# A change to a kernel

A Trainium2 kernel in Tile. Each change is traced through the code before it is run; then its result is given, and at the end why.

## The inputs

From the reference program:

~~~python
D_MODEL = 2048
BATCH = 1
SEQ = 256
DEPTH = 1
CHUNK = 64
N_META = 16
Q_BLOCK = 128
EPS = 1e-6
D_SSM = D_MODEL // 2
SSM_GROUP = 16
N_SSM_GROUPS = D_SSM // SSM_GROUP
SSM_STATE = 64
DT_MIN = 1e-3
DT_MAX = 1e-1
MLA_HEADS = 8
QK_NOPE = 128
QK_ROPE = 64
V_HEAD = 128
Q_LORA = 512
KV_LORA = 256
D_ATTN = MLA_HEADS * V_HEAD
ROPE_BASE = 10000.0
D_MIX = D_SSM + D_ATTN
D_IN = D_SSM + Q_LORA + KV_LORA + QK_ROPE
D_FF = 5504
CONV_W = 3
kernel_name = "hybrid_s5_mla_convffn_block"
_first_inputs = setup_inputs
_narrow_inputs = setup_inputs
~~~

The reference program's inputs, by name, type and shape:

~~~text
x: float32 [1, 256, 2048]
meta_tokens: float32 [16, 2048]
mix_norm: float32 [1, 2048]
w_in: float32 [1, 2048, 1856]
lam_re: float32 [1, 64, 64]
lam_im: float32 [1, 64, 64]
log_dt: float32 [1, 64]
b_re: float32 [1, 64, 64, 16]
b_im: float32 [1, 64, 64, 16]
c_re: float32 [1, 64, 16, 64]
c_im: float32 [1, 64, 16, 64]
d_skip: float32 [1, 1024]
w_glu: float32 [1, 1024, 1024]
b_glu: float32 [1, 1024]
q_a_norm: float32 [1, 512]
w_q_b: float32 [1, 512, 1536]
kv_a_norm: float32 [1, 256]
w_kv_b: float32 [1, 256, 2048]
out_norm_ssm: float32 [1, 1024]
out_norm_attn: float32 [1, 1024]
w_out: float32 [1, 2048, 2048]
ffn_norm: float32 [1, 2048]
w_up: float32 [1, 2048, 11008]
conv_w: float32 [1, 3, 5504]
conv_b: float32 [1, 5504]
w_down: float32 [1, 5504, 2048]
final_norm: float32 [2048]
~~~

## The kernel

This version passes the check below. Parts that the changes do not touch are left out, as marked.

~~~python
import math
import numpy as np
import concourse.bass as bass
import concourse.tile as tile
from concourse import mybir
from concourse.masks import make_identity
F32 = mybir.dt.float32
F32R = mybir.dt.float32r
BF16 = mybir.dt.bfloat16
I32 = mybir.dt.int32
AF = mybir.ActivationFunctionType
ALU = mybir.AluOpType
AX = mybir.AxisListType
PSUM = bass.MemoryType.PSUM
P = 128
RAW_BUFS = 4
SPLIT_BUFS = 3
D = 2048
KT = D // P
SEQ = 256
META = 16
L = SEQ + META
T0 = META - 2
TG = L - T0
DS = 1024
ST = DS // P
QL = 512
KVL = 256
H = 8
NOPE = 128
ROPE = 64
VH = 128
FF = 5504
FT = FF // P
EPS = 1e-6
SCALE = 1.0 / math.sqrt(NOPE + ROPE)
NEG = -1.0e30
G = 64
C = 16
NQ = G // 2
Q = 4
NJ = L // Q
VEC = {}
# ... lines 44 to 48 left out
NV = _o
TWO_PI_A = 6.28125
TWO_PI_B = float((np.array([2 * math.pi - TWO_PI_A], np.float32).view(np.uint32) & np.uint32(0xFFFFF000)).view(np.float32)[0])
TWO_PI_C = float(np.float32(2 * math.pi - TWO_PI_A - TWO_PI_B))
MAGIC = 12582912.0
LN2_A = 0.693359375
LN2_B = math.log(2.0) - LN2_A
CB = 8
class Stream:
    def __init__(self, nc, pool, src):
        self.nc, self.pool, self.src = nc, pool, src
        self.total = src.shape[0]
        self.loaded, self.split, self.left, self.n, self.first = [], [], [], 0, True
        self.done, self.half = 0, 28
    def load(self):
        n = self.n
        self.n += 1
        raw = self.pool.tile([P, CB, P], F32, name=f"raw{n}", tag="raw", bufs=RAW_BUFS)
        for i in range(2 if n == 0 else 1):
            part = slice(4 * i, 4 * i + 4) if n == 0 else slice(0, CB)
            dma = self.nc.sync.dma_start(out=raw[:, part].rearrange("p a b -> p (a b)"),
                                         in_=self.src[n][:, part.start * P:part.stop * P])
            self.last = dma.ins
        self.loaded.append(raw)
    def ahead(self, n):
        nc = self.nc
        while len(self.split) < n:
# ... lines 76 to 80 left out
            wh = self.pool.tile([P, CB, P], F32R, name="wh", tag="wh", bufs=SPLIT_BUFS)
            wl = self.pool.tile([P, CB, P], F32R, name="wl", tag="wl", bufs=SPLIT_BUFS)
# ... lines 83 to 97 left out
    def chunk(self):
        self.ahead(1)
        self.done += 1
        return self.split.pop(0)
    def blocks(self, n):
        k = 0
        while k < n:
            if not self.left:
                wh, wl = self.chunk()
                self.left = [(wh[:, i], wl[:, i]) for i in range(CB)]
                self.ahead(self.look)
            m = min(len(self.left), n - k)
            part, self.left = self.left[:m], self.left[m:]
            yield k, part
            k += m
            self.tick(0.33 * m)
    def gemm(self, ps, xs, start=True, stop=True):
        pe, n = self.nc.tensor, len(xs)
        for k, part in self.blocks(n):
            for i, (wh, wl) in enumerate(part):
                xh, xl = xs[k + i]
                pe.matmul(ps, lhsT=wh, rhs=xh, start=start and k + i == 0, stop=False)
                pe.matmul(ps, lhsT=wh, rhs=xl, start=False, stop=False)
            for i, (wh, wl) in enumerate(part):
                pe.matmul(ps, lhsT=wl, rhs=xs[k + i][0], start=False, stop=stop and k + i == n - 1)
    def gemm_half(self, ps, xs):
        pe = self.nc.tensor
        assert self.done == self.half and not self.left
        both = self.chunk()
        self.ahead(self.look)
        for k, x in enumerate(xs):
            for i, x_ in enumerate(x):
                pe.matmul(ps, lhsT=both[k // CB][:, k % CB], rhs=x_,
                          start=k + i == 0, stop=k + i == len(xs))
            self.tick(0.23)
    def gemm_wide(self, ps, xs):
        pe, n = self.nc.tensor, len(xs)
        def heads(k, part):
            for i, (wh, wl) in enumerate(part):
                pe.matmul(ps, lhsT=wh, rhs=xs[k + i], start=k + i == 0, stop=k + i == n - 1)
        def tails(k, part):
            for i, (wh, wl) in enumerate(part):
                pe.matmul(ps[:, 0], lhsT=wl, rhs=xs[k + i][:, 0], start=False, stop=False)
        for k, part in self.blocks(n):
            for f in (heads, tails) if k == 0 else (tails, heads):
                f(k, part)
def body(tc, nc, A, out, dbg=None):
    from contextlib import ExitStack, nullcontext
    v, s, pe, gp = nc.vector, nc.scalar, nc.tensor, nc.gpsimd
    def dump(name, ap):
        if dbg and name in dbg:
            nc.sync.dma_start(out=dbg[name], in_=ap)
    with ExitStack() as top:
        const = top.enter_context(tc.tile_pool(name="const", bufs=1))
        wpool = top.enter_context(tc.tile_pool(name="wpool", bufs=1))
        pmm = top.enter_context(tc.tile_pool(name="pmm", bufs=1, space=PSUM))
        W = Stream(nc, wpool, A["w_stream"])
        def ps_mm(name):
            return pmm.tile([P, 512], F32, name=name, tag="mm", bufs=2)
        def ps_ax(name, tag="sc"):
            return pmm.tile([P, 512], F32, name=name, tag=tag, bufs=2)
        vec = const.tile([P, NV], F32, name="vec")
        hT = const.tile([P, KT, L], F32, name="hT")
        prm = const.tile([P, 3, NQ], F32, name="prm")
        Bp = const.tile([P, 2, NQ, C], F32, name="Bp", tag="Bp")
        Cp = const.tile([P, 2, NQ, C], F32, name="Cp")
        dsk = const.tile([P, NQ], F32, name="dsk")
        rot = const.tile([P, 2, L], F32, name="rot")
        own = const.tile([32, 2], F32, name="own")
        def load(dst, src):
            nc.sync.dma_start(out=dst, in_=src)
        def load_h(k0, k1):
            load(hT[:, k0:k1, :], A["hT"][:, k0:k1, :])
# ... lines 171 to 182 left out
        W.load()
        def col(name, k):
            o = VEC[name] + k
            return vec[:, o:o + 1]
        ones = const.tile([P, P], F32, name="ones")
        v.memset(ones, 1.0)
        wm = ps_ax("warm")
        for _ in range(11):
            pe.matmul(wm[:, 0:P], lhsT=ones, rhs=ones, start=True, stop=True)
        ident = const.tile([P, P], F32, name="ident")
        make_identity(nc, ident)
        mq = const.tile([1, P], BF16, name="mq")
        gp.memset(mq, 0.0)
        gp.memset(mq[:, 0:64], 1.0)
        mneg = const.tile([1, 64], BF16, name="mneg")
        gp.memset(mneg, NEG)
        chains = []
        def tick(us):
            for c in list(chains):
                c[1] -= us
                while c[1] <= 0 and c in chains:
                    more = next(c[0], None)
                    if more is None:
                        chains.remove(c)
                    else:
                        c[1] += more
        def start(chain, us=0.0):
            chains.append([chain, us])
        def drain():
            while chains:
                tick(1.0)
        W.tick, W.look = tick, 0
        def rstd_cols(acc, n, width, nt, name, by_root=False):
# ... lines 216 to 220 left out
            def tiny(i, dt=F32):
                return const.tile([P, 4], dt, name=f"{i}_{name}", tag=f"rs_{i}", bufs=2)[0:nt, 0:nb]
# ... lines 223 to 238 left out
        def rstd(acc, n, width, nt, name, got, wait=5.0, urgent=False):
            r = const.tile([P, L], F32, name=f"r_{name}", tag="rs_r", bufs=2)[:, :width]
            got.append(r)
            with tc.high_priority() if urgent else nullcontext():
                y = rstd_cols(acc, n, width, nt, name)
            yield wait
            with tc.high_priority() if urgent else nullcontext():
                ps = ps_ax(f"pb_{name}")
                for b in range(width // nt):
                    pe.matmul(ps[:, b * nt:(b + 1) * nt], lhsT=y[:, b:b + 1].to_broadcast([nt, P]),
                              rhs=ident[0:nt, 0:nt], start=True, stop=True)
                s.copy(out=r, in_=ps[:, :width])
        def preload(func, after):
            d = const.tile([1, 1], F32, name="tbl", tag="tbl")
            s.activation(out=d, in_=after, func=func)
        def square_add(acc, x, width, first, eng=v):
            sq = const.tile([P, L], F32, name="sq", tag="sq", bufs=2)[:, :width]
            s.activation(out=acc if first else sq, in_=x, func=AF.Square)
            if not first:
                eng.tensor_tensor(out=acc, in0=acc, in1=sq, op=ALU.add)
        MUL, ADD, SUB = ALU.mult, ALU.add, ALU.subtract
        def tt(o, a, b, op):
            v.tensor_tensor(out=o, in0=a, in1=b, op=op)
        mix = top.enter_context(ExitStack())
        s5x = ExitStack()
        s5 = s5x.enter_context(tc.tile_pool(name="s5", bufs=1))
        att = mix.enter_context(tc.tile_pool(name="att", bufs=1, side="right"))
        hgx = ExitStack()
        hgp = hgx.enter_context(tc.tile_pool(name="hg", bufs=1, side="right"))
        hgh = hgp.tile([P, KT, L], F32R, name="hgh")
        hgl = hgp.tile([P, KT, L], F32R, name="hgl")
        u = s5.tile([P, ST, L], F32, name="u", tag="u_nat")
        u4 = s5.tile([P, NQ, NJ], F32, name="u4", tag="u4")
        acc = const.tile([P, L], F32, name="ss_h", tag="ss", bufs=2)
# ... lines 273 to 285 left out
        got = []
        start(rstd(acc, D, L, 68, "h", got, 10.0, True), 4.0)
        def z_tile(m, ps):
            c0 = T0 if 8 <= m < 12 else 0
            (W.gemm if m < 14 else W.gemm_half)(ps[:, :L - c0],
                                                [(hgh[:, k, c0:], hgl[:, k, c0:]) for k in range(KT)])
            return ps
        first.append(z_tile(4, ps_ax("pz4", "py")))
        for t_, src in ((Bp, "ssm_b"), (Cp, "ssm_c")):
# ... lines 295 to 300 left out
        load(own, A["own"])
        drain()
        r0 = got[0]
        def small(name):
            return s5.tile([P, NQ], F32, name=name)
        def exp_exact(o, x, tag):
# ... lines 307 to 316 left out
            ki = s5.tile([P, NQ], I32, name=f"ki{tag}")
# ... lines 318 to 325 left out
        n_, sn, cs = small("n_"), small("sn"), small("cs")
        v.tensor_scalar(out=n_, in0=ai, scalar1=1.0 / (2 * math.pi), scalar2=MAGIC, op0=MUL, op1=ADD)
        v.tensor_scalar(out=n_, in0=n_, scalar1=MAGIC, scalar2=None, op0=SUB)
        for c_ in (TWO_PI_A, TWO_PI_B, TWO_PI_C):
# ... lines 330 to 337 left out
        pw = s5.tile([P, 2, NQ, 5], F32, name="pw")
# ... lines 339 to 353 left out
        A4, A8, A16 = (s5.tile([P, 2, 2, NQ], F32, name=n) for n in ("A4", "A8", "A16"))
        gp.tensor_copy(out=A4[:, 0, 0], in_=pw[:, 0, :, 4])
        gp.tensor_copy(out=A4[:, 1, 0], in_=pw[:, 1, :, 4])
# ... lines 357 to 382 left out
        Bb = s5.tile([P, 2, NQ, C], F32, name="Bb")
        t1 = s5.tile([P, NQ, C], F32, name="t1", tag="T0")
# ... lines 385 to 393 left out
        dump("Bb", Bb)
        dump("pw", pw)
        Xs = [s5.tile([P, 4, 2, 4, 2, C], F32, name=f"X{i}", tag=f"xy{3 * i}") for i in range(2)]
        for X in Xs:
            gp.memset(X[0:64, :, :, :, 1, :], 0.0)
            gp.memset(X[64:128, :, :, :, 0, :], 0.0)
        S = s5.tile([P, NJ, 2, NQ], F32, name="S", tag="S")
        lins = [s5.tile([P, 2, 4, P], F32, name=f"lin{i}", tag=f"xy{i + 1}") for i in range(2)]
        def gtt(o, a, b, op):
            gp.tensor_tensor(out=o, in0=a, in1=b, op=op)
        def products(a, bb, qs, n, mul=gtt):
            ar_, ai_ = (x.unsqueeze(3).to_broadcast([P, 4, n, C]) for x in a)
            br_, bi_ = (bb[:, c_, qs].unsqueeze(2).to_broadcast([P, 4, n, C]) for c_ in range(2))
            w_ = "U" if mul is tt else "T"
            T = [s5.tile([P, 4, n, C], F32, name=w_, tag=f"{w_}{i}") for i in range(4)]
            mul(T[0], br_, ar_, MUL)
            mul(T[1], bi_, ai_, MUL)
            mul(T[2], br_, ai_, MUL)
            mul(T[3], bi_, ar_, MUL)
            return T
        def ssm_spread(t0, n):
            for qd in range(4):
                for i in range(4):
                    src = u[32 * qd:32 * qd + 32, t0:t0 + n, i:L:Q]
                    dst = u4[32 * i:32 * i + 32, 4 * t0 + qd:4 * (t0 + n):4, :]
                    if (qd + i) % 2:
                        v.tensor_copy(out=dst, in_=src)
                    else:
                        s.copy(out=dst, in_=src)
        def ssm_in(b):
            qs = slice(4 * b, 4 * b + 4)
            f, X = (tt if b % 2 else gtt), Xs[b % 2]
            T = products([pw[:, c_, qs, 3::-1] for c_ in range(2)], Bb, qs, 4, f)
            for g2 in range(2):
                h_ = slice(64 * g2, 64 * g2 + 64)
                f(X[h_, :, 0, :, g2, :], T[0][h_], T[1][h_], SUB)
                f(X[h_, :, 1, :, g2, :], T[2][h_], T[3][h_], ADD)
            lin = lins[b % 2]
            for c_ in range(2):
                pt = ps_ax(f"ptx{b}_{c_}", "pt")
                for q in range(4):
                    pe.transpose(pt[:, q * P:(q + 1) * P], X[:, q, c_].rearrange("p i g c -> p (i g c)"), ident)
                s.copy(out=lin[:, c_].rearrange("p q n -> p (q n)"), in_=pt)
            for c_ in range(2):
                ps = ps_ax(f"psin{b}_{c_}", "py")
                for q in range(4):
                    pe.matmul(ps[:, q * NJ:(q + 1) * NJ], lhsT=lin[:, c_, q, :], rhs=u4[:, 4 * b + q, :],
                              start=True, stop=True)
                s.copy(out=S[:, :, c_, qs].rearrange("p j q -> p q j"),
                       in_=ps[:, :4 * NJ].rearrange("p (q j) -> p q j", q=4))
            R = s5.tile([P, 2, NJ // 2, 2, 4], F32, name="R", tag=f"Yd{b % 2}")
            for step, a_ in ((2, A4), (4, A8)):
                n = NJ // step
                T = [R[:, r, :n] for r in range(2)]
                to = S[:, step - 1::step, :, qs]
                for r in range(2):
                    f(T[r], S[:, step // 2 - 1::step, :, qs],
                      a_[:, r, :, qs].unsqueeze(1).to_broadcast([P, n, 2, 4]), MUL)
                f(to, to, T[0], ADD)
                f(to, to, T[1][:, :, ::-1], ADD)
        def rotate(dst, src, c0, w_):
            sw = att.tile([P, L], F32, name="sw", tag="sw", bufs=2)[:, :w_]
            for blk in range(4):
                a_, b_ = 32 * blk, 32 * (blk ^ 1)
                s.copy(out=sw[b_:b_ + 32], in_=src[a_:a_ + 32])
            tt(sw, sw, rot[:, 1, c0:c0 + w_], MUL)
            tt(dst, src, rot[:, 0, c0:c0 + w_], MUL)
            tt(dst, dst, sw, ADD)
        def norm_split(acc, src, n, width, feat, gname, hi, lo, tag, pace=0.0):
            got = []
            yield from rstd(acc, feat, width, 68 if width == L else 86, tag, got)
            r_ = got[0]
            for k in range(n):
                with tc.issue_after(W.last_lo) if pace else nullcontext():
                    v.scalar_tensor_tensor(out=src[:, k], in0=src[:, k], scalar=col(gname, k), in1=r_,
                                           op0=MUL, op1=MUL)
                s.copy(out=hi[:, k], in_=src[:, k])
                tt(lo[:, k], src[:, k], hi[:, k].bitcast(F32), SUB)
                if pace:
                    yield pace
        def new_acc(tag, width):
            return const.tile([P, L], F32, name=f"ss_{tag}", tag="ss", bufs=2)[:, :width]
        W.look = SPLIT_BUFS - 1
        qa = att.tile([P, 4, TG], F32, name="qa", tag="qa")
        kva = att.tile([P, 2, L], F32, name="kva", tag="kva")
        kr = att.tile([P, L], F32, name="kr")
        qahl = att.tile([P, 2, 4, TG], F32R, name="qahl", tag="yb")
        qah, qal = qahl[:, 0], qahl[:, 1]
        kvhl = att.tile([P, 2, 2, L], F32R, name="kvhl", tag="kvhl")
        kvh, kvl = kvhl[:, 0], kvhl[:, 1]
        for m in range(15):
# ... lines 485 to 488 left out
            tt(dst, ps[:, :w_], r0[:, c0:], MUL)
            if m == 14:
                sw = att.tile([P, L], F32, name="sw", tag="sw", bufs=2)
# ... lines 492 to 503 left out
            if m in (3, 5, 7):
                ssm_spread(*{3: (0, 4), 5: (4, 2), 7: (6, 2)}[m])
            for b in {6: (0,), 7: (1, 2), 8: (3, 4), 9: (5, 6), 10: (7,)}.get(m, ()):
                ssm_in(b)
        dump("u", u)
        dump("qa", qa)
        dump("kva", kva)
        dump("S", S)
        hgx.close()
        late = mix.enter_context(tc.tile_pool(name="late", bufs=1, side="right", reuse_waits="tile"))
        krt = late.tile([P, L], F32, name="krt", tag="p_", bufs=2)
        rotate(krt, kr, 0, L)
        krr = att.tile([P, 2, L], F32, name="krr", tag="kva")
# ... lines 517 to 519 left out
        def ps_any(i):
            return ps_ax("pqkv", ("pt", "py")[i // 2 % 2]) if i // 2 % 3 else ps_mm("pqkv")
        qn = late.tile([P, H, TG], F32, name="qn", tag="n1")
        qr = att.tile([P, 4, TG], F32, name="qr", tag="qa")
        kn = late.tile([P, H, L], F32, name="kn", tag="n2")
# ... lines 525 to 540 left out
        pm = late.tile([2, H, META], F32, name="pm")
        mx8 = late.tile([2, H], F32, name="mx8")
# ... lines 543 to 550 left out
        KB = ((0, 72), (72, 72), (144, 128))
        V = late.tile([P, 3, H * VH], F32, name="V", tag="V")
        for b, (t0, n) in enumerate(KB):
# ... lines 554 to 562 left out
        dump("qn", qn)
        dump("qr", qr)
        dump("kn", kn)
        dump("krr", krt)
        dump("V0", V[0:72, 0])
        Yall = [s5.tile([P, 2, 4, 2, 5, C], F32, name=f"Yall{i}", tag=f"xy{i}") for i in range(4)]
        for b in range(8):
            qs = slice(4 * b, 4 * b + 4)
            Yb = Yall[b // 2][:, b % 2]
            T = products([pw[:, c_, qs, :] for c_ in range(2)], Cp, qs, 5)
            gtt(Yb[:, :, 0], T[0], T[1], ADD)
            gtt(Yb[:, :, 1], T[3], T[2], SUB)
        yb = att.tile([P, H, TG], F32, name="yb", tag="yb")
        pmz = att.tile([2, H, P], F32, name="pmz", tag="kvhl")
        gp.memset(pmz, 0.0)
        tt(pmz[:, :, 0:META], pm, mx8.unsqueeze(2).to_broadcast([2, H, META]), MUL)
        BL = ((0, 144, 80, 2), (144, 272, 208, 130))
        prob, pTs, pys = {}, {}, {}
        def scores(h):
# ... lines 582 to 587 left out
            st = late.tile([P, 3, 2], F32, name="st", tag="st", bufs=3)
            p_ = late.tile([P, 416], F32, name="p_", tag="p_", bufs=2)
# ... lines 590 to 603 left out
        def turn(h):
            p_ = prob.pop(h)
            pt1, py = ps_ax(f"pt{h}", "pt"), ps_ax(f"py{h}", "py")
            for kb in range(2):
                for b in range(2):
                    pe.transpose(pt1[0:72, 256 * kb + P * b:256 * kb + P * b + P],
                                 p_[:, BL[b][0] + 72 * kb:BL[b][0] + 72 * kb + 72], ident)
            pe.transpose(py[:, 382:510], p_[:, 288:416], ident)
            pe.matmul(py[:, 510:512], lhsT=pmz[:, h, :], rhs=ident[0:2, 0:2], start=True, stop=True)
            pT = late.tile([P, 642], F32, name="pT", tag="pT", bufs=2)
            s.copy(out=pT[0:72, 130:642], in_=pt1[0:72])
            v.tensor_copy(out=pT[:, 0:130], in_=py[:, 382:512])
            pTs[h], pys[h] = pT, py
        def values(h):
            pT, py = pTs.pop(h), pys.pop(h)
            hs = slice(h * VH, (h + 1) * VH)
            pe.matmul(py[:, 0:TG], lhsT=V[0:72, 0, hs], rhs=pT[0:72, P:P + TG], start=True, stop=False)
            pe.matmul(py[:, 2:TG], lhsT=V[0:72, 1, hs], rhs=pT[0:72, P + TG:], start=False, stop=False)
            pe.matmul(py[:, P + 2:TG], lhsT=V[:, 2, hs], rhs=pT[:, 0:P], start=False, stop=True)
            s.copy(out=yb[:, h], in_=py[:, 0:TG])
            square_add(yacc, yb[:, h], TG, h == 0)
            if h == H - 1:
                preload(AF.Gelu_apprx_tanh, yb[0:1, h, 0:1])
# ... lines 627 to 634 left out
        dump("yb", yb)
        ybh = late.tile([P, H, TG], F32R, name="ybh", tag="n1")
        ybl = late.tile([P, H, TG], F32R, name="ybl", tag="n2")
        start(norm_split(yacc, yb, H, TG, DS, "oattn", ybh, ybl, "yb", 1.5), 3.0)
        def fill(mul, tag, lo, hi, step, a_):
            n, h_ = len(range(lo, hi, step)), step // 2
            T = [s5.tile([P, 4, 2, NQ], F32, name="T", tag=f"{tag}{i}")[:, :n] for i in range(2)]
            E = S[:, lo:hi:step]
            for r in range(2):
                mul(T[r], S[:, lo - h_:hi - h_:step], a_[:, r].unsqueeze(1).to_broadcast([P, n, 2, NQ]), MUL)
            mul(E, E, T[0], ADD)
            mul(E, E, T[1][:, :, ::-1], ADD)
        fill(gtt, "T", 2, 3, 2, A4)
        for n in range(1, NJ // 4):
            j = 4 * n + 3
            pr_ = s5.tile([P, 2, 2, NQ], F32, name="pr_", tag="pr_", bufs=2)
# ... lines 651 to 656 left out
        dump("Hs", S)
        y4 = s5.tile([P, NQ, NJ], F32, name="y4", tag="u_nat")
        for b in range(8):
            qs = slice(4 * b, 4 * b + 4)
            tt(y4[:, qs], u4[:, qs], dsk[:, qs].unsqueeze(2).to_broadcast([P, 4, NJ]), MUL)
        Yd = [s5.tile([P, 4, 2, 4, 2, C], F32, name=f"Yd{i}", tag=f"Yd{i}") for i in range(2)]
        lit = s5.tile([P, 2, 4, P], F32, name="lit")
        BB = const.tile([P, 2, 4, 2, 2, C], F32, name="BB", tag="Bp")
        for i in range(2):
            gp.memset(Yd[i][0:64, :, :, :, 1, :], 0.0)
            gp.memset(Yd[i][64:128, :, :, :, 0, :], 0.0)
        gp.memset(BB[0:64, :, :, :, 1, :], 0.0)
        gp.memset(BB[64:128, :, :, :, 0, :], 0.0)
        gp.memset(lit, 0.0)
        g = late.tile([P, ST, L], F32, name="g", tag="V")
        def kernel_block(b):
            qs = slice(4 * b, 4 * b + 4)
            Yb, Yo, li, Bd = Yall[b // 2][:, b % 2], Yd[b % 2], lit[:, b % 2], BB[:, b % 2]
            for g2 in range(2):
                h_ = slice(64 * g2, 64 * g2 + 64)
                for c_ in range(2):
                    gp.tensor_copy(out=Bd[h_, :, c_, g2, :], in_=Bb[h_, c_, qs, :])
                    s.copy(out=Yo[h_, :, c_, :, g2, :], in_=Yb[h_, :, c_, 1:5])
            pk = ps_ax(f"pki{b}", "pt")
            for q in range(4):
                for c_ in range(2):
                    pe.matmul(pk[0:32, q * 64:(q + 1) * 64], lhsT=Bd[:, q, c_].rearrange("p g c -> p (g c)"),
                              rhs=Yb[:, q, c_, 0:4].rearrange("p k c -> p (k c)"), start=c_ == 0, stop=c_ == 1)
            v.tensor_tensor(out=li[0:32].rearrange("p q (k g c) -> p (q k) g c", k=4, g=2),
                            in0=pk[0:32, 0:256].rearrange("p (q c) -> p q c", c=C).unsqueeze(2)
                            .to_broadcast([32, 16, 2, C]),
                            in1=own.unsqueeze(1).unsqueeze(3).to_broadcast([32, 16, 2, C]), op=MUL)
            for i in range(1, 4):
                (s.copy, v.tensor_copy, v.tensor_copy)[i - 1](
                    out=li[32 * i:32 * i + 32, :, 32 * i:], in_=li[0:32, :, :P - 32 * i])
        def ssm_out(b):
            qs = slice(4 * b, 4 * b + 4)
            Yo, li = Yd[b % 2], lit[:, b % 2]
            py = ps_ax(f"pyo{b}", "py")
            for q in range(4):
                o_ = py[:, q * NJ:(q + 1) * NJ]
                pe.matmul(o_, lhsT=li[:, q, :], rhs=u4[:, 4 * b + q, :], start=True, stop=False)
                for c_ in range(2):
                    pe.matmul(o_[:, 1:], lhsT=Yo[:, q, c_].rearrange("p i g c -> p (i g c)"),
                              rhs=S[:, 0:NJ - 1, c_, 4 * b + q], start=False, stop=c_ == 1)
            tt(y4[:, qs, :], y4[:, qs, :], py[:, :4 * NJ].rearrange("p (q j) -> p q j", q=4), ADD)
            s.activation(out=y4[:, qs, :], in_=y4[:, qs, :], func=AF.Gelu_apprx_tanh)
        def gather(t0, n):
            for qd in range(4):
                for i in range(4):
                    src = y4[32 * i:32 * i + 32, 4 * t0 + qd:4 * (t0 + n):4, :]
                    dst = g[32 * qd:32 * qd + 32, t0:t0 + n, i:L:Q]
                    if (qd + i) % 2:
                        v.tensor_copy(out=dst, in_=src)
                    else:
                        s.copy(out=dst, in_=src)
        def gelu_split():
            for t0 in range(0, ST, 4):
                gather(t0, 4)
                yield 1.0
            for k in range(ST):
                s.copy(out=ghl[:, 0, k], in_=g[:, k, T0:])
                tt(ghl[:, 1, k], g[:, k, T0:], ghl[:, 0, k].bitcast(F32), SUB)
                yield 0.6
        kernel_block(0)
        for b in range(8):
            if b < 7:
                kernel_block(b + 1)
            tick(3.4)
            ssm_out(b)
        dump("y4", y4)
        preload(AF.Sigmoid, y4[0:1, NQ - 1, NJ - 1:NJ])
        ghl = s5.tile([P, 2, ST, TG], F32R, name="ghl", tag="S")
        start(gelu_split())
        def w_out(xh, xl, ds_, then=None):
            for d in ds_:
                ps = ps_mm("po")
                W.gemm(ps[:, :TG], [(xh[:, k], xl[:, k]) for k in range(8)])
                tt(hT[:, d, T0:], hT[:, d, T0:], ps[:, :TG], ADD)
                if then:
                    then(d)
        w_out(ybh, ybl, range(7))
        drain()
        ya = s5.tile([P, ST, TG], F32, name="ya", tag="u_nat")
        acc = new_acc("ya", TG)
        for m in range(ST):
            ps = ps_mm("pg")
            W.gemm(ps[:, :TG], [(ghl[:, 0, k], ghl[:, 1, k]) for k in range(8)])
            sg = late.tile([P, TG], F32, name="sg", tag="p_", bufs=2)
            s.activation(out=sg, in_=ps[:, :TG], func=AF.Sigmoid, bias=col("bglu", m))
            tt(ya[:, m], g[:, m, T0:], sg, MUL)
            if m == ST - 1:
                preload(AF.Silu, sg[0:1, 0:1])
            square_add(acc, ya[:, m], TG, m == 0)
        yah = att.tile([P, ST, TG], F32R, name="yah", tag="yb")
        yal = late.tile([P, ST, TG], F32R, name="yal", tag="V")
        start(norm_split(acc, ya, ST, TG, DS, "ossm", yah, yal, "ya", 1.2), 4.0)
# ... lines 754 to 757 left out
        up = upx.enter_context(tc.tile_pool(name="up", bufs=1, reuse_waits="tile"))
        h2 = up.tile([P, KT, 2, TG], F32R, name="h2")
        h2h, h2l = h2[:, :, 0], h2[:, :, 1]
        acc = const.tile([P, L], F32, name="ss_f", tag="ss", bufs=2)[:, :TG]
        def split_h2(k):
            s.activation(out=h2h[:, k], in_=hT[:, k, T0:], func=AF.Copy, scale=col("ffn", k))
            v.scalar_tensor_tensor(out=h2l[:, k], in0=hT[:, k, T0:], scalar=col("ffn", k),
                                   in1=h2h[:, k].bitcast(F32), op0=MUL, op1=SUB)
            square_add(acc, hT[:, k, T0:], TG, k == 0)
        w_out(yah, yal, range(16), split_h2)
        dump("h2", hT[:, :, T0:])
        mix.close()
        fp = top.enter_context(tc.tile_pool(name="ffn", bufs=1, side="right", reuse_waits="tile"))
        mm = fp.tile([P, FT, 2, SEQ], F32R, name="mm")
        got = []
        start(rstd(acc, D, TG, 86, "f", got), 3.0)
        for f in range(FT):
# ... lines 775 to 779 left out
            gt = up.tile([P, TG], F32, name="gt", tag="gt", bufs=2)
            tt(gt, psg, r2, MUL)
            cv = up.tile([P, SEQ], F32, name="cv", tag="cv", bufs=2)
# ... lines 783 to 788 left out
            vl = up.tile([P, SEQ], F32, name="vl", tag="vl", bufs=2)
# ... lines 790 to 796 left out
        acc = const.tile([P, L], F32, name="ss_o", tag="ss", bufs=2)[:, :SEQ]
# ... lines 798 to 812 left out
        with tc.tile_pool(name="res", bufs=1, reuse_waits="tile") as rp:
            for d4 in range(4):
                for tb in range(2):
# ... lines 816 to 819 left out
                    o = rp.tile([P, 512], F32, name="o", tag=f"o{d4}{tb}")
# ... lines 821 to 825 left out
def layout(x, meta_tokens, mix_norm, w_in, lam_re, lam_im, log_dt, b_re, b_im, c_re, c_im, d_skip, w_glu, b_glu,
# ... lines 827 to 829 left out
    A = {}
    h = np.concatenate([meta_tokens, x[0]], axis=0)
    A["hT"] = f(h.T.reshape(KT, P, L).transpose(1, 0, 2))
    def blocks(w, cols):
        w = w[:, cols]
        k, m = w.shape
        return w.reshape(k // P, P, m // P, P).transpose(2, 0, 1, 3).reshape(-1, P, P)
# ... lines 837 to 842 left out
    qn = (hd * 192 + ar(128)[None]).ravel()
    qr = (hd * 192 + 128 + ar(64)[None]).ravel()
# ... lines 845 to 857 left out
    def vc(a):
        return a.reshape(-1, P).T
# ... lines 860 to 863 left out
    def st(a):
        a = a.reshape((NQ, 2, 64) + a.shape[2:])
        return a.transpose((1, 2, 0) + tuple(range(3, a.ndim))).reshape((P, NQ) + a.shape[3:])
# ... lines 867 to 869 left out
    A["own"] = np.repeat(np.eye(2, dtype=np.float32), C, axis=0)
    A["ssm_d"] = f(np.tile(d_skip[0].reshape(NQ, 32).T, (4, 1)))
# ... lines 872 to 877 left out
def kernel(**inputs):
# ... lines 879 to 882 left out
    aps = {k: nc.dram_tensor(f"in_{k}", a.shape, mybir.dt.from_np(a.dtype), kind="ExternalInput").ap()
           for k, a in arrays.items()}
    o = nc.dram_tensor("out_dram", (SEQ, D), F32, kind="ExternalOutput").ap()
# ... lines 886 to 891 left out
~~~

## The check

Each version is built for the chip and then run in the instruction-level simulator with its race detector on. The run must end, and the outputs must be finite and agree with the reference within bounds. A version can fail by a data race, a semaphore race, a deadlock, NaN or inf, wrong values, a read of memory that it has not written, or a refusal by the build. The simulator fills memory that was never written with NaN and refuses most reads of bytes that still belong to an earlier tile. Tile gives a tile its slot at its first write; tiles of one tag take their slots in the order in which the code first writes them, while other ready work may be reordered; a deadlock over slots is found when the kernel is built. The race detector takes semaphore waits and drains, with what follows from them, as order. Queue order serves between TensorE's matmuls and transposes, except in the row-tile case below; on another engine it does not order a compute instruction's write after an earlier compute instruction's read, whatever the distance. It also counts as data races, when nothing orders them, two engines on one PSUM bank and 32-partition quadrant, reads included; two matmuls from different row tiles of one tiling mode into one bank and quadrant; and two Pool instructions in which different Q7 cores both read or both write the same 16 partitions, the cores being counted from each operand's start partition. A wait on an engine's compute instruction covers its earlier compute instructions. Most reads of SBUF or PSUM bytes last written under another tensor's name are refused, padding included.

## Change 1, to the kernel above

~~~diff
--- before.py
+++ after.py
@@ -40,6 +40,10 @@
 NQ = G // 2
 Q = 4
 NJ = L // Q
+NT = G // 4
+J0 = T0 // Q
+NS = NJ - J0
+TS = Q * NS
 VEC = {}
 _o = 0
 for _n, _w in (("mix", 16), ("ffn", 16), ("fin", 16), ("qa", 4), ("kva", 2), ("ossm", 8),
@@ -159,11 +163,10 @@
         vec = const.tile([P, NV], F32, name="vec")
         hT = const.tile([P, KT, L], F32, name="hT")
         prm = const.tile([P, 3, NQ], F32, name="prm")
-        Bp = const.tile([P, 2, NQ, C], F32, name="Bp", tag="Bp")
-        Cp = const.tile([P, 2, NQ, C], F32, name="Cp")
-        dsk = const.tile([P, NQ], F32, name="dsk")
+        BC = const.tile([P, 2, 2, NQ, C], F32, name="BC", tag="BC")
+        Bp, Cp = BC[:, 0], BC[:, 1]
+        dsk = const.tile([P, NT // 2, 2, C], F32, name="dsk")
         rot = const.tile([P, 2, L], F32, name="rot")
-        own = const.tile([32, 2], F32, name="own")
         def load(dst, src):
             nc.sync.dma_start(out=dst, in_=src)
         def load_h(k0, k1):
@@ -267,8 +270,8 @@
         hgp = hgx.enter_context(tc.tile_pool(name="hg", bufs=1, side="right"))
         hgh = hgp.tile([P, KT, L], F32R, name="hgh")
         hgl = hgp.tile([P, KT, L], F32R, name="hgl")
-        u = s5.tile([P, ST, L], F32, name="u", tag="u_nat")
-        u4 = s5.tile([P, NQ, NJ], F32, name="u4", tag="u4")
+        u = s5.tile([P, ST, Q, NJ], F32, name="u", tag="u_nat")
+        u4 = s5.tile([P, NT, 2, NJ], F32, name="u4", tag="u4")
         acc = const.tile([P, L], F32, name="ss_h", tag="ss", bufs=2)
         first = [ps_mm("pz0"), ps_mm("pz1"), ps_ax("pz2", "pt"), ps_ax("pz3", "pt")]
         for kq in range(4):
@@ -298,7 +301,6 @@
         load(vec[:, KT:], A["vecs"][:, KT:])
         load(dsk, A["ssm_d"])
         load(rot, A["rot"])
-        load(own, A["own"])
         drain()
         r0 = got[0]
         def small(name):
@@ -391,14 +393,11 @@
         tt(t1, Bp[:, 0], cib, MUL)
         tt(Bb[:, 1], Bb[:, 1], t1, ADD)
         v.tensor_scalar(out=Cp[:, 1], in0=Cp[:, 1], scalar1=-1.0, scalar2=None, op0=MUL)
-        dump("Bb", Bb)
-        dump("pw", pw)
-        Xs = [s5.tile([P, 4, 2, 4, 2, C], F32, name=f"X{i}", tag=f"xy{3 * i}") for i in range(2)]
-        for X in Xs:
-            gp.memset(X[0:64, :, :, :, 1, :], 0.0)
-            gp.memset(X[64:128, :, :, :, 0, :], 0.0)
+        XL = s5.tile([P, 2, 2, 512], F32, name="XL", tag="xl")
+        X2 = XL[:, 0].rearrange("p b (t r s i c) -> p b t r s i c", t=2, r=2, s=2, i=Q)
+        R2 = s5.tile([P, 2, 2, NJ // 2, 2, 4], F32, name="R", tag="R")
+        lin2 = XL[:, 1].rearrange("p b (t r n) -> p b t r n", t=2, r=2)
         S = s5.tile([P, NJ, 2, NQ], F32, name="S", tag="S")
-        lins = [s5.tile([P, 2, 4, P], F32, name=f"lin{i}", tag=f"xy{i + 1}") for i in range(2)]
         def gtt(o, a, b, op):
             gp.tensor_tensor(out=o, in0=a, in1=b, op=op)
         def products(a, bb, qs, n, mul=gtt):
@@ -411,37 +410,40 @@
             mul(T[2], br_, ai_, MUL)
             mul(T[3], bi_, ar_, MUL)
             return T
-        def ssm_spread(t0, n):
-            for qd in range(4):
-                for i in range(4):
-                    src = u[32 * qd:32 * qd + 32, t0:t0 + n, i:L:Q]
-                    dst = u4[32 * i:32 * i + 32, 4 * t0 + qd:4 * (t0 + n):4, :]
-                    if (qd + i) % 2:
-                        v.tensor_copy(out=dst, in_=src)
-                    else:
-                        s.copy(out=dst, in_=src)
+        def ssm_spread():
+            for x in range(8):
+                t_lo, s2, g2 = x // 4, x // 2 % 2, x % 2
+                for i in range(Q):
+                    r = 64 * s2 + C * i
+                    load(u4[r:r + C, t_lo::2, g2, :], u[C * x:C * x + C, :, i, :])
         def ssm_in(b):
             qs = slice(4 * b, 4 * b + 4)
-            f, X = (tt if b % 2 else gtt), Xs[b % 2]
-            T = products([pw[:, c_, qs, 3::-1] for c_ in range(2)], Bb, qs, 4, f)
-            for g2 in range(2):
-                h_ = slice(64 * g2, 64 * g2 + 64)
-                f(X[h_, :, 0, :, g2, :], T[0][h_], T[1][h_], SUB)
-                f(X[h_, :, 1, :, g2, :], T[2][h_], T[3][h_], ADD)
-            lin = lins[b % 2]
-            for c_ in range(2):
-                pt = ps_ax(f"ptx{b}_{c_}", "pt")
-                for q in range(4):
-                    pe.transpose(pt[:, q * P:(q + 1) * P], X[:, q, c_].rearrange("p i g c -> p (i g c)"), ident)
-                s.copy(out=lin[:, c_].rearrange("p q n -> p (q n)"), in_=pt)
-            for c_ in range(2):
-                ps = ps_ax(f"psin{b}_{c_}", "py")
-                for q in range(4):
-                    pe.matmul(ps[:, q * NJ:(q + 1) * NJ], lhsT=lin[:, c_, q, :], rhs=u4[:, 4 * b + q, :],
-                              start=True, stop=True)
-                s.copy(out=S[:, :, c_, qs].rearrange("p j q -> p q j"),
-                       in_=ps[:, :4 * NJ].rearrange("p (q j) -> p q j", q=4))
-            R = s5.tile([P, 2, NJ // 2, 2, 4], F32, name="R", tag=f"Yd{b % 2}")
+            f, X = (tt if b % 2 else gtt), X2[:, b % 2]
+            T = products([pw[:, c_, qs, 4:0:-1] for c_ in range(2)], Bb, qs, 4, f)
+            T = [t_.rearrange("p (t s) i c -> p t s (i c)", s=2) for t_ in T]
+            Xv = X.rearrange("p t r s i c -> p t r s (i c)")
+            f(Xv[:, :, 0], T[0], T[1], SUB)
+            f(Xv[:, :, 1], T[2], T[3], ADD)
+            lin = lin2[:, b % 2]
+            pt = ps_ax(f"ptx{b}", "pt")
+            for t in range(2):
+                for c_ in range(2):
+                    o_ = P * (2 * t + c_)
+                    pe.transpose(pt[:, o_:o_ + P], X[:, t, c_].rearrange("p s i c -> p (s i c)"), ident)
+            s.copy(out=lin.rearrange("p t r n -> p (t r n)"), in_=pt)
+            ps = [ps_ax(f"psin{b}_{s2}", "py") for s2 in range(2)]
+            for t in range(2):
+                for c_ in range(2):
+                    o_ = NJ * (2 * t + c_)
+                    for s2 in range(2):
+                        for g2 in range(2):
+                            k_, n_ = slice(64 * s2, 64 * s2 + 64), slice(64 * g2, 64 * g2 + 64)
+                            pe.matmul(ps[s2][n_, o_:o_ + NJ], lhsT=lin[k_, t, c_, n_], rhs=u4[k_, 2 * b + t, g2, :],
+                                      start=True, stop=True)
+            for s2 in range(2):
+                s.copy(out=S[:, :, :, 4 * b + s2:4 * b + 4:2].rearrange("p j r t -> p t r j"),
+                       in_=ps[s2][:, :4 * NJ].rearrange("p (t r j) -> p t r j", t=2, r=2))
+            R = R2[:, b % 2]
             for step, a_ in ((2, A4), (4, A8)):
                 n = NJ // step
                 T = [R[:, r, :n] for r in range(2)]
@@ -461,7 +463,7 @@
             tt(dst, dst, sw, ADD)
         def norm_split(acc, src, n, width, feat, gname, hi, lo, tag, pace=0.0):
             got = []
-            yield from rstd(acc, feat, width, 68 if width == L else 86, tag, got)
+            yield from rstd(acc, feat, width, {L: 68, TG: 86, TS: 65}[width], tag, got)
             r_ = got[0]
             for k in range(n):
                 with tc.issue_after(W.last_lo) if pace else nullcontext():
@@ -486,7 +488,10 @@
             w_ = L - c0
             ps = first[m] if m < len(first) else z_tile(m, ps_mm(f"pz{m}"))
             dst = u[:, m] if m < 8 else qa[:, m - 8] if m < 12 else kva[:, m - 12] if m < 14 else kr
-            tt(dst, ps[:, :w_], r0[:, c0:], MUL)
+            if m < 8:
+                tt(dst, ps[:, :L].rearrange("p (j i) -> p i j", i=Q), r0.rearrange("p (j i) -> p i j", i=Q), MUL)
+            else:
+                tt(dst, ps[:, :w_], r0[:, c0:], MUL)
             if m == 14:
                 sw = att.tile([P, L], F32, name="sw", tag="sw", bufs=2)
                 for e in range(2):
@@ -501,14 +506,10 @@
                 start(norm_split(acc, qa, 4, TG, QL, "qa", qah, qal, "qa"), 4.0)
             if m == 13:
                 start(norm_split(acc, kva, 2, L, KVL, "kva", kvh, kvl, "kva"), 4.0)
-            if m in (3, 5, 7):
-                ssm_spread(*{3: (0, 4), 5: (4, 2), 7: (6, 2)}[m])
-            for b in {6: (0,), 7: (1, 2), 8: (3, 4), 9: (5, 6), 10: (7,)}.get(m, ()):
+            if m == 7:
+                ssm_spread()
+            for b in {8: (0,), 9: (1, 2), 10: (3, 4), 11: (5, 6), 12: (7,)}.get(m, ()):
                 ssm_in(b)
-        dump("u", u)
-        dump("qa", qa)
-        dump("kva", kva)
-        dump("S", S)
         hgx.close()
         late = mix.enter_context(tc.tile_pool(name="late", bufs=1, side="right", reuse_waits="tile"))
         krt = late.tile([P, L], F32, name="krt", tag="p_", bufs=2)
@@ -560,18 +561,41 @@
                     pe.matmul(ps[:n], lhsT=kvl[:, k, xs], rhs=wvf[k][0][:, cs_], start=False, stop=False)
                     pe.matmul(ps[:n], lhsT=kvh[:, k, xs], rhs=wvf[k][1][:, cs_], start=False, stop=k == 1)
                 s.copy(out=V[:n, b, cs_], in_=ps[:n])
-        dump("qn", qn)
-        dump("qr", qr)
-        dump("kn", kn)
-        dump("krr", krt)
-        dump("V0", V[0:72, 0])
-        Yall = [s5.tile([P, 2, 4, 2, 5, C], F32, name=f"Yall{i}", tag=f"xy{i}") for i in range(4)]
+        Y = s5.tile([P, NQ, 2, Q, C], F32, name="Y")
         for b in range(8):
             qs = slice(4 * b, 4 * b + 4)
-            Yb = Yall[b // 2][:, b % 2]
-            T = products([pw[:, c_, qs, :] for c_ in range(2)], Cp, qs, 5)
-            gtt(Yb[:, :, 0], T[0], T[1], ADD)
-            gtt(Yb[:, :, 1], T[3], T[2], SUB)
+            T = products([pw[:, c_, qs, 0:Q] for c_ in range(2)], Cp, qs, Q)
+            gtt(Y[:, qs, 0], T[0], T[1], ADD)
+            gtt(Y[:, qs, 1], T[3], T[2], SUB)
+        def kernel_blocks():
+            pk = [ps_ax(f"pk{g2}", "pt") for g2 in range(2)]
+            for t in range(NT):
+                for s2 in range(2):
+                    q, r = 2 * t + s2, 32 * (2 * (t % 2) + s2)
+                    for c_ in range(2):
+                        for g2 in range(2):
+                            k_ = slice(64 * g2, 64 * g2 + 64)
+                            pe.matmul(pk[g2][r:r + 32, 64 * (t // 2):64 * (t // 2) + 64],
+                                      lhsT=Bb[k_, c_, 2 * t:2 * t + 2, :].rearrange("p s c -> p (s c)"),
+                                      rhs=Y[k_, q, c_].rearrange("p k c -> p (k c)"), start=c_ == 0, stop=c_ == 1,
+                                      tile_position=(64 * g2, r))
+            ks = s5.tile([P, NT // 2, 2, Q * C], F32, name="ks", tag="R")
+            for g2 in range(2):
+                src = pk[g2].rearrange("p (t k) -> p t k", k=Q * C)
+                tt(ks[:, :, g2, 0:C], src[:, :, 0:C], dsk[:, :, g2], ADD)
+                s.copy(out=ks[:, :, g2, C:], in_=src[:, :, C:])
+            for t_lo in range(2):
+                gp.memset(li[t_lo], 0.0)
+                for s2 in range(2):
+                    r = 32 * (2 * t_lo + s2) + C * s2
+                    for i in range(Q):
+                        w_ = C * (Q - i)
+                        o_ = 64 * s2 + C * i
+                        load(li[t_lo][o_:o_ + C, :, :, o_:o_ + w_].rearrange("p t g n -> p (t g) n"),
+                             ks[r:r + C, :, :, 0:w_].rearrange("p t g n -> p (t g) n"))
+        li = [pool.tile([P, NT // 2, 2, P], F32, name=f"li{i}", tag=tag)
+              for i, (pool, tag) in enumerate(((s5, "xl"), (const, "BC")))]
+        kernel_blocks()
         yb = att.tile([P, H, TG], F32, name="yb", tag="yb")
         pmz = att.tile([2, H, P], F32, name="pmz", tag="kvhl")
         gp.memset(pmz, 0.0)
@@ -632,7 +656,6 @@
                 turn(h - 1)
             if h >= 2:
                 values(h - 2)
-        dump("yb", yb)
         ybh = late.tile([P, H, TG], F32R, name="ybh", tag="n1")
         ybl = late.tile([P, H, TG], F32R, name="ybl", tag="n2")
         start(norm_split(yacc, yb, H, TG, DS, "oattn", ybh, ybl, "yb", 1.5), 3.0)
@@ -654,103 +677,73 @@
             if n % 2 == 0:
                 fill(tt, "U", j - 6, j, 4, A8)
                 fill(*((tt, "U") if n == NJ // 4 - 1 else (gtt, "T")), j - 7, j, 2, A4)
-        dump("Hs", S)
-        y4 = s5.tile([P, NQ, NJ], F32, name="y4", tag="u_nat")
-        for b in range(8):
-            qs = slice(4 * b, 4 * b + 4)
-            tt(y4[:, qs], u4[:, qs], dsk[:, qs].unsqueeze(2).to_broadcast([P, 4, NJ]), MUL)
-        Yd = [s5.tile([P, 4, 2, 4, 2, C], F32, name=f"Yd{i}", tag=f"Yd{i}") for i in range(2)]
-        lit = s5.tile([P, 2, 4, P], F32, name="lit")
-        BB = const.tile([P, 2, 4, 2, 2, C], F32, name="BB", tag="Bp")
-        for i in range(2):
-            gp.memset(Yd[i][0:64, :, :, :, 1, :], 0.0)
-            gp.memset(Yd[i][64:128, :, :, :, 0, :], 0.0)
-        gp.memset(BB[0:64, :, :, :, 1, :], 0.0)
-        gp.memset(BB[64:128, :, :, :, 0, :], 0.0)
-        gp.memset(lit, 0.0)
-        g = late.tile([P, ST, L], F32, name="g", tag="V")
-        def kernel_block(b):
-            qs = slice(4 * b, 4 * b + 4)
-            Yb, Yo, li, Bd = Yall[b // 2][:, b % 2], Yd[b % 2], lit[:, b % 2], BB[:, b % 2]
+        y4 = s5.tile([P, NT, 2, NJ], F32, name="y4", tag="u_nat")
+        g = late.tile([P, ST, Q, NS], F32, name="g", tag="V")
+        def ssm_out(b):
+            py = [ps_ax(f"pyo{b}_{g2}", "py") for g2 in range(2)]
             for g2 in range(2):
-                h_ = slice(64 * g2, 64 * g2 + 64)
+                for n in range(4):
+                    t = 4 * b + n
+                    pe.matmul(py[g2][:, n * NJ:(n + 1) * NJ], lhsT=li[t % 2][:, t // 2, g2, :], rhs=u4[:, t, g2, :],
+                              start=n == 0, stop=False, skip_group_check=True)
+            for n in range(4):
                 for c_ in range(2):
-                    gp.tensor_copy(out=Bd[h_, :, c_, g2, :], in_=Bb[h_, c_, qs, :])
-                    s.copy(out=Yo[h_, :, c_, :, g2, :], in_=Yb[h_, :, c_, 1:5])
-            pk = ps_ax(f"pki{b}", "pt")
-            for q in range(4):
-                for c_ in range(2):
-                    pe.matmul(pk[0:32, q * 64:(q + 1) * 64], lhsT=Bd[:, q, c_].rearrange("p g c -> p (g c)"),
-                              rhs=Yb[:, q, c_, 0:4].rearrange("p k c -> p (k c)"), start=c_ == 0, stop=c_ == 1)
-            v.tensor_tensor(out=li[0:32].rearrange("p q (k g c) -> p (q k) g c", k=4, g=2),
-                            in0=pk[0:32, 0:256].rearrange("p (q c) -> p q c", c=C).unsqueeze(2)
-                            .to_broadcast([32, 16, 2, C]),
-                            in1=own.unsqueeze(1).unsqueeze(3).to_broadcast([32, 16, 2, C]), op=MUL)
-            for i in range(1, 4):
-                (s.copy, v.tensor_copy, v.tensor_copy)[i - 1](
-                    out=li[32 * i:32 * i + 32, :, 32 * i:], in_=li[0:32, :, :P - 32 * i])
-        def ssm_out(b):
-            qs = slice(4 * b, 4 * b + 4)
-            Yo, li = Yd[b % 2], lit[:, b % 2]
-            py = ps_ax(f"pyo{b}", "py")
-            for q in range(4):
-                o_ = py[:, q * NJ:(q + 1) * NJ]
-                pe.matmul(o_, lhsT=li[:, q, :], rhs=u4[:, 4 * b + q, :], start=True, stop=False)
-                for c_ in range(2):
-                    pe.matmul(o_[:, 1:], lhsT=Yo[:, q, c_].rearrange("p i g c -> p (i g c)"),
-                              rhs=S[:, 0:NJ - 1, c_, 4 * b + q], start=False, stop=c_ == 1)
-            tt(y4[:, qs, :], y4[:, qs, :], py[:, :4 * NJ].rearrange("p (q j) -> p q j", q=4), ADD)
-            s.activation(out=y4[:, qs, :], in_=y4[:, qs, :], func=AF.Gelu_apprx_tanh)
-        def gather(t0, n):
-            for qd in range(4):
-                for i in range(4):
-                    src = y4[32 * i:32 * i + 32, 4 * t0 + qd:4 * (t0 + n):4, :]
-                    dst = g[32 * qd:32 * qd + 32, t0:t0 + n, i:L:Q]
-                    if (qd + i) % 2:
-                        v.tensor_copy(out=dst, in_=src)
-                    else:
-                        s.copy(out=dst, in_=src)
+                    for s2 in range(2):
+                        q = 2 * (4 * b + n) + s2
+                        for g2 in range(2):
+                            k_ = slice(64 * g2, 64 * g2 + 64)
+                            pe.matmul(py[g2][64 * s2:64 * s2 + 64, n * NJ + 1:(n + 1) * NJ],
+                                      lhsT=Y[k_, q, c_].rearrange("p k c -> p (k c)"), rhs=S[k_, 0:NJ - 1, c_, q],
+                                      start=False, stop=n == 3 and c_ == 1, skip_group_check=True)
+            for g2 in range(2):
+                s.activation(out=y4[:, 4 * b:4 * b + 4, g2, :],
+                             in_=py[g2][:, :4 * NJ].rearrange("p (t j) -> p t j", t=4), func=AF.Gelu_apprx_tanh)
+        def gather():
+            for x in range(8):
+                t_lo, s2, g2 = x // 4, x // 2 % 2, x % 2
+                for i in range(Q):
+                    r = 64 * s2 + C * i
+                    load(g[C * x:C * x + C, :, i, :], y4[r:r + C, t_lo::2, g2, J0:])
         def gelu_split():
-            for t0 in range(0, ST, 4):
-                gather(t0, 4)
-                yield 1.0
             for k in range(ST):
-                s.copy(out=ghl[:, 0, k], in_=g[:, k, T0:])
-                tt(ghl[:, 1, k], g[:, k, T0:], ghl[:, 0, k].bitcast(F32), SUB)
+                s.copy(out=ghl[:, 0, k], in_=g[:, k].rearrange("p i j -> p (i j)"))
+                tt(ghl[:, 1, k], g[:, k].rearrange("p i j -> p (i j)"), ghl[:, 0, k].bitcast(F32), SUB)
                 yield 0.6
-        kernel_block(0)
-        for b in range(8):
-            if b < 7:
-                kernel_block(b + 1)
+        for b in range(4):
             tick(3.4)
             ssm_out(b)
-        dump("y4", y4)
-        preload(AF.Sigmoid, y4[0:1, NQ - 1, NJ - 1:NJ])
-        ghl = s5.tile([P, 2, ST, TG], F32R, name="ghl", tag="S")
-        start(gelu_split())
+        gather()
+        preload(AF.Sigmoid, y4[0:1, NT - 1, 1, NJ - 1:NJ])
+        ghl = s5.tile([P, 2, ST, TS], F32R, name="ghl", tag="S")
+        start(gelu_split(), 8.0)
         def w_out(xh, xl, ds_, then=None):
             for d in ds_:
                 ps = ps_mm("po")
-                W.gemm(ps[:, :TG], [(xh[:, k], xl[:, k]) for k in range(8)])
-                tt(hT[:, d, T0:], hT[:, d, T0:], ps[:, :TG], ADD)
+                w_ = xh.shape[-1]
+                W.gemm(ps[:, :w_], [(xh[:, k], xl[:, k]) for k in range(8)])
+                if w_ == TG:
+                    tt(hT[:, d, T0:], hT[:, d, T0:], ps[:, :TG], ADD)
+                else:
+                    o_ = hT[:, d, Q * J0:].rearrange("p (j i) -> p i j", i=Q)
+                    tt(o_, o_, ps[:, :TS].rearrange("p (i j) -> p i j", i=Q), ADD)
                 if then:
                     then(d)
         w_out(ybh, ybl, range(7))
         drain()
-        ya = s5.tile([P, ST, TG], F32, name="ya", tag="u_nat")
-        acc = new_acc("ya", TG)
+        ya = s5.tile([P, ST, TS], F32, name="ya", tag="u_nat")
+        acc = new_acc("ya", TS)
         for m in range(ST):
             ps = ps_mm("pg")
-            W.gemm(ps[:, :TG], [(ghl[:, 0, k], ghl[:, 1, k]) for k in range(8)])
-            sg = late.tile([P, TG], F32, name="sg", tag="p_", bufs=2)
-            s.activation(out=sg, in_=ps[:, :TG], func=AF.Sigmoid, bias=col("bglu", m))
-            tt(ya[:, m], g[:, m, T0:], sg, MUL)
+            W.gemm(ps[:, :TS], [(ghl[:, 0, k], ghl[:, 1, k]) for k in range(8)])
+            sg = late.tile([P, TS], F32, name="sg", tag="p_", bufs=2)
+            s.activation(out=sg, in_=ps[:, :TS], func=AF.Sigmoid, bias=col("bglu", m))
+            tt(ya[:, m], g[:, m].rearrange("p i j -> p (i j)"), sg, MUL)
             if m == ST - 1:
                 preload(AF.Silu, sg[0:1, 0:1])
-            square_add(acc, ya[:, m], TG, m == 0)
-        yah = att.tile([P, ST, TG], F32R, name="yah", tag="yb")
-        yal = late.tile([P, ST, TG], F32R, name="yal", tag="V")
-        start(norm_split(acc, ya, ST, TG, DS, "ossm", yah, yal, "ya", 1.2), 4.0)
+            square_add(acc, ya[:, m], TS, m == 0)
+        yah = att.tile([P, ST, TS], F32R, name="yah", tag="yb")
+        yal = late.tile([P, ST, TS], F32R, name="yal", tag="V")
+        start(norm_split(acc, ya, ST, TS, DS, "ossm", yah, yal, "ya", 1.2), 4.0)
         w_out(ybh, ybl, range(7, 16))
         assert not chains
         s5x.close()
@@ -765,7 +758,6 @@
                                    in1=h2h[:, k].bitcast(F32), op0=MUL, op1=SUB)
             square_add(acc, hT[:, k, T0:], TG, k == 0)
         w_out(yah, yal, range(16), split_h2)
-        dump("h2", hT[:, :, T0:])
         mix.close()
         fp = top.enter_context(tc.tile_pool(name="ffn", bufs=1, side="right", reuse_waits="tile"))
         mm = fp.tile([P, FT, 2, SEQ], F32R, name="mm")
@@ -867,8 +859,12 @@
     A["ssm_lam"] = f(np.stack([st(lam_re[0]), st(lam_im[0]), st(np.repeat(log_dt[0][:, None], 64, axis=1))], axis=1))
     A["ssm_b"] = f(np.stack([st(b_re[0]), st(b_im[0])], axis=1))
     A["ssm_c"] = f(np.stack([st(c_re[0].transpose(0, 2, 1)), st(c_im[0].transpose(0, 2, 1))], axis=1))
-    A["own"] = np.repeat(np.eye(2, dtype=np.float32), C, axis=0)
-    A["ssm_d"] = f(np.tile(d_skip[0].reshape(NQ, 32).T, (4, 1)))
+    d = d_skip[0].reshape(NT // 2, 2, 2, 2, C)
+    dm = np.zeros((2, 2, 2, C, NT // 2, 2, C), np.float32)
+    for c in range(C):
+        for s2 in range(2):
+            dm[:, s2, s2, c, :, :, c] = d[:, :, s2, :, c].transpose(1, 0, 2)
+    A["ssm_d"] = f(dm.reshape(P, NT // 2, 2, C))
     pos = np.arange(L, dtype=np.float32)
     inv = (1.0 / (np.float32(10000.0) ** (np.arange(0, ROPE, 2, dtype=np.float32) / np.float32(ROPE)))).astype(np.float32)
     ang = (inv[:, None] * pos[None, :]).astype(np.float64)
~~~

### Trace

1. Hunks in order.
 - Constants: NT=16, J0=14//4=3, NS=65, TS=260.
 - Const tiles: BC holds Bp and Cp (8192 B), dsk is reshaped, own is dropped.
 - u becomes [P,8,4,68] and u4 becomes [P,16,2,68].
 - XL (tag xl), R2 (tag R) and the views X2 and lin2 replace Xs, lins and the Yd-tagged R.
 - ssm_spread becomes 32 DMAs. ssm_in uses 64-row tiles and two "py" banks.
 - norm_split takes its chunk from a dict with 260→65. The z loop moves ssm_in to m=8..12.
 - Y and kernel_blocks (pk in "pt", ks on tag R, li on tags xl and BC) replace Yall and kernel_block.
 - The output stage: y4, g, ssm_out in 4 trips instead of 8, gather by DMA, gelu_split with an 8.0 delay.
 - w_out gains a width branch. ya, yah, yal and ghl are TS wide. Host: ssm_d is rebuilt.

2. u and u4. `tt(dst, ps[:, :L].rearrange("p (j i) -> p i j"...` writes [P,4,68] into u[:, m]. Channel 128m+16x+c is group 8m+x, and with x=4·t_lo+2·s2+g2 the tile index is t=2m+t_lo. x=0,i=0 writes u4 rows 0:16 at t even, g2=0. x=3,i=2 writes rows 96:112 at g2=1. x=7,i=3 writes rows 112:128 at t odd, g2=1. Both sides are [16,8,68], and all of u4 is written before ssm_in(0) at m=8. Closed.

3. ssm_in. `4:0:-1` takes powers 4,3,2,1 and Y takes powers 0..3. Before it was 3..0 and 1..4, so one factor of A moves from the output side into S. The scan is linear and A commutes, so the result is kept. X2 per b is 2·2·2·4·16=512, which matches. The transpose puts (s,i,c) on partitions, as u4 has them. Columns reach 272 of 512.

4. Do two row tiles meet in one bank there? `ps[s2][n_, ...]` with `lhsT=lin[k_...]`: rows 0:64 go only to ps[0] and rows 64:128 only to ps[1]. The copy to S separates reuses of a slot. `S[:, :, :, 4 * b + s2:4 * b + 4:2]` takes q=4b+2t+s2. Closed.

5. kernel_blocks. t=0,s2=0 goes to rows 0:32, columns 0:64. t=7,s2=1 goes to rows 96:128, columns 192:256. t=15,s2=1 goes to rows 96:128, columns 448:512. Row tile 64·g2 writes only pk[g2]. A start clears the bits of bank and quadrant only; the earlier group in that quadrant is complete, so its data stay, as the Trainium skill states in its PSUM page. Row r=32(2·t_lo+s2)+16·s2 picks s=s2, and the Toeplitz widths are 64,48,32,16. dsk's diagonal (t_lo,s2,s2,c) has the same rows. li[0] is 8192 B in the xl slot, whose last user is ssm_in(7). li[1] is 8192 B in BC, whose last reader is the Y products. Closed.

6. ssm_out banks. For py[g2], n=0 starts over 128 partitions, and n=1..3 find cleared bits and overwrite. The Y matmuls then add on columns n·68+1 to n·68+67. The 128-row li matmuls and the 64-row Y matmuls are different tiling modes. Within the 64-row mode py[g2] sees only row tile 64·g2. Closed against the stated rule.

7. Widths. g is 8·4·65=2080 floats in the V slot of 3072. ghl is 4160 in S's 4352. ya is 2080 in 2176. 260/65=4 columns fit the [P,4] tiles. In w_out, hT from token 12 has 260 columns in (i j) order, matching ps. Tokens 12 and 13 also change, but later reads start at T0. yah grows its tag by 64 B, which is small.

8. The removed trips also carried `tick(3.4)`. The chain in flight is `start(norm_split(yacc, yb, H, TG, DS, "oattn", ybh, ybl, "yb", 1.5), 3.0)`, and it writes ybh and ybl. Question: is it finished when `w_out(ybh, ybl, range(7))` is traced? Its needs are 3.0 to start, 5.0 for the rstd wait, then 1.5 per k.
 - Old: 8 ticks give 27.2. k=7 is written once 3+5+7·1.5=18.5 has passed, at the sixth tick.
 - New, trip b=0: 3.0−3.4=−0.4, the first part runs and yields 5.0, leaving 4.6.
 - b=1: 1.2 left.
 - b=2: −2.2. The r matmul and k=0 run, giving −0.7; k=1 runs, giving 0.8.
 - b=3: −2.6. k=2 runs, giving −1.1; k=3 runs, giving 0.4.
 So after the loop ybh[:,0:4] and ybl[:,0:4] are traced, and k=4..7 are not.

9. Can something else advance the chain first? gather, preload and `start(gelu_split(), 8.0)` do not tick. `drain()` comes only after w_out. In the state recurrence three lines (651 to 653) are left out; pr_ needs one product and two adds there, and no tick is printed. The left-out part of ahead shows none either.

10. First gemm of w_out, d=0. `blocks(8)` takes a chunk of CB=8 blocks, and `self.tick(0.33 * m)` stands after the yield. The z tiles used 14·16/8=28 whole chunks (`self.half` is 28), and one more whole chunk goes to gemm_half. If the stream is still aligned, all 8 blocks come in one part, and `xh, xl = xs[k + i]` reads ybh[:,4..7] before any tick. If a part were split, at most 7·0.33=2.31 could pass before block 7 is read, while k=7 needs 4.9. Block 7 is read too early either way.

11. What do those reads meet? `ybh = late.tile([P, H, TG], F32R, name="ybh", tag="n1")` took qn's slot at its k=0 write, and ybl took kn's. ybh[:,7] has no earlier writer in traced order, so Tile has no dependency that makes the matmul wait for the later s.copy. The bytes there were last written as qn or kn, and such a read is refused. Reordering cannot help: the tracked relation is a write after that read.

12. Other chains. gelu_split is emptied by the drain before the glu gemms. The ya chain needs 4+5+8·1.2=18.6, against 9·8·0.33=23.76 of ticks before `assert not chains`. Both close.

13. Weighing. The layout algebra, row tiles, written bits and slot sizes hold. The certain fault is the halved number of ticks: the first projection reads ybh and ybl blocks not yet produced, on every schedule. The forecast is a read of memory that still holds another tile's data. The remaining doubt is an unseen tick in the left-out lines.

Verdict before the run: it reads memory that it has not written, or goes out of bounds (chance of passing: 9 in 100).

### Result

The version read memory that it had not written, or went out of bounds.

~~~text
RuntimeError: Attempt to read data for sbuf tensor ybh_2707 (id: 337) accessed memory that's potentially conflicting with
  - qn_1756 (line 523, 
~~~

## Trying a fix

Steps 8 to 11 found this fault: ybh_2707 (id: 337) is the tile read early, and qn_1756, line 523, is the former holder of its "n1" slot; the message is cut there. A repair must finish the "yb" chain before `w_out(ybh, ybl, range(7))`. Doubling each tick restores 27.2.

~~~diff
--- before.py
+++ after.py
@@ -711,5 +711,5 @@
                 yield 0.6
         for b in range(4):
-            tick(3.4)
+            tick(6.8)
             ssm_out(b)
         gather()
~~~

At 6.8 per trip the "yb" chain has 1.2 left after trip 0, writes k=0 to 3 in trip 1 and k=4 to 7 in trip 2, then ends, so every block of ybh and ybl has its writer before w_out. No tile or slot is added. The remaining risk is a race or wrong value in the new layout that the first refusal hid, since the failed run stopped before the glu and ffn. The printed code shows none, so a pass is likely. Chance of passing: 82 in 100.

The patched version passed the check.

The run confirms that the patched version passes the check; it was not run on a chip. The patch cures the fault: all eight blocks of `ybh` and `ybl` are written in program order before their first reader. It gives up some pacing, as blocks 0 to 3 come out in one tick and 4 to 7 in the next. By the same reading a `drain()` moved before `w_out(ybh, ybl, range(7))` would also put the writes first (not run), but it would pull `gelu_split` ahead too.

## Why change 1 failed

The deciding rule is the code's own: a chain's instructions exist only once ticks have pulled them, and the simulator refuses most reads of bytes that still belong to an earlier tile, these matmuls' among them. Before the change, eight trips of `tick(3.4)` protected these lines. A chip has no such refusal. By the emitted order its matmuls would run on stale `qn` and `kn` values and give wrong sums (not run).

The trace in hindsight. The forecast was right. Step 8 decided it, with steps 10 and 11 giving the read and the old owner; their counts hold when recounted. Step 12's 18.6 against 23.76 holds, as do step 7's sizes. Step 9 rested on left-out lines (the recurrence and `ahead`); the message and the one-line repair settle that no hidden tick supplied the missing blocks. The pass of the patched version also settles, for the simulator, the row-tile and written-bit doubts of steps 4 to 6.

To carry over. When a change takes ticks away from paced generators (a loop that loses trips is one way), lengthens their delays or moves a consumer earlier, add up the ticks that remain against the delay of the last block each chain must emit, and compare with the first consumer traced before `drain()`.
